# A change to a kernel

A Trainium2 kernel in Tile. Each change is traced through the code before it is run; then its result is given, and at the end why.

## The inputs

From the reference program:

~~~python
D_MODEL = 1024
BATCH = 1
SEQ = 1024
DEPTH = 2
N_Q_A = 8
N_KV_A = 2
HEAD_DIM_A = 64
W_A = N_Q_A * HEAD_DIM_A
W_KV_A = N_KV_A * HEAD_DIM_A
WINDOW = 128
BLOCK = 128
N_HEADS_B = 4
HEAD_DIM_B = 128
W_B = N_HEADS_B * HEAD_DIM_B
N_HEADS_C = 4
DK_C = 128
DV_C = 256
WK_C = N_HEADS_C * DK_C
WV_C = N_HEADS_C * DV_C
GATE_RANK = 16
GATE_TEMP = 16.0
N_MEM = 256
N_HEADS_M = 4
HEAD_DIM_M = 128
W_M = N_HEADS_M * HEAD_DIM_M
CHUNK = 16
EPS = 1e-6
MASK_VALUE = -1e30
MIN_GATE = 1e-30
N_EVEN = (DEPTH + 1) // 2
N_ODD = DEPTH // 2
EVEN_SIZES = (W_A, W_KV_A, W_KV_A, W_A, W_B, W_B, W_B, W_B, W_B, W_M, W_M)
ODD_SIZES = (WK_C, WK_C, WV_C, WV_C, GATE_RANK, GATE_RANK, W_M, W_M)
EVEN_IN = sum(EVEN_SIZES)
ODD_IN = sum(ODD_SIZES)
MIX_EVEN = W_A + W_B + W_M
MIX_ODD = WV_C + W_M
kernel_name = "hybrid_bidir_swa_hgrn2_gla_mem"
_drawn_inputs = setup_inputs
def setup_inputs(seed: int = 0) -> dict:
    key = jax.random.key(seed)
    ks = jax.random.split(key, 18)
    nrm = lambda k, shape, scale: jax.random.normal(k, shape, jnp.float32) * scale
    return {
        "x": nrm(ks[0], (BATCH, SEQ, D_MODEL), 1.0),
        "mem": nrm(ks[1], (BATCH, N_MEM, D_MODEL), 1.0),
        "norm_even": 1.0 + nrm(ks[2], (N_EVEN, D_MODEL), 0.02),
        "w_in_even": nrm(ks[3], (N_EVEN, D_MODEL, EVEN_IN), D_MODEL ** -0.5),
        "sink": nrm(ks[4], (N_EVEN, N_Q_A), 0.5),
        "lb_param": nrm(ks[5], (N_EVEN, 2, W_B), 0.5),
        "hgrn_norm": 1.0 + nrm(ks[6], (N_EVEN, W_B), 0.02),
        "w_out_even": nrm(ks[7], (N_EVEN, MIX_EVEN, D_MODEL), MIX_EVEN ** -0.5),
        "norm_odd": 1.0 + nrm(ks[8], (N_ODD, D_MODEL), 0.02),
        "w_in_odd": nrm(ks[9], (N_ODD, D_MODEL, ODD_IN), D_MODEL ** -0.5),
        "w_gate_up": nrm(ks[10], (N_ODD, 2, GATE_RANK, WK_C), GATE_RANK ** -0.5),
        "b_gate": nrm(ks[11], (N_ODD, 2, WK_C), 0.1),
        "gla_norm": 1.0 + nrm(ks[12], (N_ODD, WV_C), 0.02),
        "w_out_odd": nrm(ks[13], (N_ODD, MIX_ODD, D_MODEL), MIX_ODD ** -0.5),
        "mem_norm": 1.0 + nrm(ks[14], (D_MODEL,), 0.02),
        "w_mem_kv": nrm(ks[15], (DEPTH, D_MODEL, 2 * W_M), D_MODEL ** -0.5),
        "final_norm": 1.0 + nrm(ks[16], (D_MODEL,), 0.02),
    }
def setup_inputs(seed=0):
    import zlib
    import numpy as np
    out = dict(_drawn_inputs(seed))
    spreads = {}
    factors = {'norm_even': 4.539,
     'sink': 8.0,
     'hgrn_norm': 6.768,
     'norm_odd': 3.461,
     'b_gate': 3.184,
     'gla_norm': 6.894,
     'mem_norm': 8.0,
     'final_norm': 2.858}
    for name, (base, spread) in spreads.items():
        noise = np.random.default_rng([zlib.crc32(name.encode()), seed]).standard_normal(out[name].shape)
        drawn = base * np.exp(spread * noise) if base else spread * noise
        out[name] = __import__('jax').numpy.asarray(drawn.astype(out[name].dtype))
    for name, factor in factors.items():
        out[name] = (out[name] * factor).astype(out[name].dtype)
    return out
~~~

## The kernel

This version passes the check below. Parts that the changes do not touch are left out, as marked.

~~~python
import math
from contextlib import ExitStack
import concourse.bass as bass
import concourse.tile as tile
from concourse import mybir
from concourse.masks import make_identity
from concourse._compat import with_exitstack
F32 = mybir.dt.float32
F32R = mybir.dt.float32r
I32 = mybir.dt.int32
AF = mybir.ActivationFunctionType
ALU = mybir.AluOpType
AX = mybir.AxisListType
PSUM = bass.MemoryType.PSUM
P = 128
D = 1024
SEQ = 1024
NT = SEQ // P
KT = D // P
EPS = 1e-6
NMEM = 256
MASK = -1e30
def sub(a, off, dims):
    return bass.AP(tensor=a.tensor, offset=a.offset + off, ap=[a.ap[0]] + [list(d) for d in dims])
def f32(a):
    return a.bitcast(F32)
@with_exitstack
def tile_kernel(ctx, tc, x, mem, norm_even, w_in_even, sink, lb_param, hgrn_norm, w_out_even,
# ... lines 29 to 32 left out
    w_in = [w_in_even[0], w_in_odd[0]]
    w_out = [w_out_even[0], w_out_odd[0]]
    cp = ctx.enter_context(tc.tile_pool(name="cp", bufs=1))
    sb = ctx.enter_context(tc.tile_pool(name="sb", bufs=1))
    pp = ctx.enter_context(tc.tile_pool(name="pp", bufs=1, space=PSUM))
    dp = ctx.enter_context(tc.tile_pool(name="dp", bufs=1, space=bass.MemoryType.DRAM))
    BUFS = dict(hT=4, wr=2, wh=3, wl=3, big=2, t8=3, i4=4, s4=4, ms=3, xi=2, t2=3, sf=4, sm=7, sm5=2, tsm=2)
    PTAG = dict(mm="mm", lv="lv", at="at", so="so", u="lv", kt="at")
    PBUFS = dict(mm=2, lv=2, at=2, so=2)
    n_ = [0]
    def st(shape, tag, dt=F32):
        n_[0] += 1
        return sb.tile(shape, dt, tag=tag, name=f"{tag}_{n_[0]}", bufs=BUFS[tag])
    def pt(tag, shape=(P, 512)):
        n_[0] += 1
        tag = PTAG[tag]
        return pp.tile(list(shape), F32, tag=tag, name=f"p{tag}_{n_[0]}", bufs=PBUFS[tag])
    ident = cp.tile([P, P], F32, name="ident", tag="ident")
    make_identity(nc, ident)
    NV = 52
    vrow = st([NV, P], "t2")
    V_NE, V_NO, V_MN, V_HN, V_GN, V_LB, V_BG = 0, 8, 16, 24, 28, 36, 44
    for off, src, n in ((V_NE, norm_even[0], 8), (V_NO, norm_odd[0], 8), (V_MN, mem_norm, 8),
                        (V_HN, hgrn_norm[0], 4), (V_GN, gla_norm[0], 8)):
# ... lines 57 to 61 left out
    vec = cp.tile([P, NV], F32, name="vec", tag="vec")
    nc.vector.tensor_copy(vec, vps)
    lbv = vec[:, V_LB:V_LB + 8]
    lbt = cp.tile([P, 4, 8], F32, name="lbt", tag="lbt")
# ... lines 66 to 69 left out
    nc.vector.reciprocal(lbx, lbe)
    nc.vector.tensor_tensor(lbe, lbe, lbx, ALU.mult)
    nc.vector.tensor_tensor(lblo, lbe, lbe, ALU.subtract)
    nc.vector.tensor_scalar(lb1, lblo, -1.0, 1.0, ALU.mult, ALU.add)
    mi = cp.tile([P, 2, 32], I32, name="mi", tag="mi")
    nc.gpsimd.iota(mi[:, 0, :], pattern=[[0, 32]], base=0, channel_multiplier=1)
    nc.gpsimd.iota(mi[:, 1, :], pattern=[[1, 32]], base=0, channel_multiplier=0)
    nc.vector.tensor_tensor(mi[:, 0, :], mi[:, 0, :], mi[:, 1, :], ALU.bitwise_xor)
    nc.vector.tensor_scalar(mi[:, 0, :], mi[:, 0, :], 31, None, ALU.bitwise_and)
    masks = {}
    for w in (16, 8, 4, 2, 1):
        m = cp.tile([P, 32], I32, name=f"mask{w}", tag=f"mask{w}")
        if w < 16:
            nc.vector.tensor_scalar(mi[:, 1, :], mi[:, 0, :], float(w), None, ALU.is_ge)
            nc.vector.tensor_scalar(m, mi[:, 0, :], float(2 * w), None, ALU.is_lt)
            nc.vector.tensor_tensor(m, m, mi[:, 1, :], ALU.mult)
        else:
            nc.vector.tensor_scalar(m, mi[:, 0, :], float(w), None, ALU.is_lt)
        masks[w] = m
    qsc = cp.tile([P, 4], F32, name="qsc", tag="qsc")
    nsl = cp.tile([P, 8], F32, name="nsl", tag="nsl")
    skr = cp.tile([P, 8], F32, name="skr", tag="skr")
    sks = cp.tile([P, 8], F32, name="sks", tag="sks")
    nc.gpsimd.dma_start(skr, sink[0:1, :].to_broadcast([P, 8]) if hasattr(sink, "to_broadcast") else sink[0].partition_broadcast(P))
    for h in range(8):
        g, kv = h % 4, h // 4
        nc.gpsimd.memset(qsc[64 * kv:64 * kv + 64, g:g + 1], 0.125 * 2.0 ** (h + 1))
        nc.gpsimd.memset(nsl[:, h:h + 1], -(2.0 ** -(h + 1)))
        nc.vector.tensor_scalar(sks[:, h:h + 1], skr[:, h:h + 1], 2.0 ** (h + 1), None, ALU.mult)
    def rsqrt(ss, n, scale):
        w = st([P, 3, 8], "sm")
        a, y, t = (w[:, i, :n] for i in range(3))
        nc.vector.tensor_scalar(a, ss, scale, EPS, ALU.mult, ALU.add)
        ti = t.bitcast(I32)
        nc.vector.tensor_scalar(ti, a.bitcast(I32), 1, None, ALU.logical_shift_right)
        nc.vector.tensor_scalar(y.bitcast(I32), ti, -1, 0x5F3759DF, ALU.mult, ALU.add)
        for _ in range(3):
            nc.vector.tensor_tensor(t, y, y, ALU.mult)
            nc.vector.scalar_tensor_tensor(t, t, -0.5, a, ALU.mult, ALU.mult)
            nc.vector.scalar_tensor_tensor(y, t, 1.5, y, ALU.add, ALU.mult)
        return y
    def load(dst, src):
        return tc.keep_in_program_order(nc.sync.dma_start(dst, src))
    def half(th):
        return slice(th * 512, th * 512 + 512)
    def split_w(raw, hi, lo):
        nc.scalar.copy(hi, raw)
        nc.vector.tensor_tensor(lo, raw, f32(hi), ALU.subtract)
    def load_fm(w, cols):
        n = sum(c[1] for c in cols)
        raw = st([P, KT, n], "wr")
        o = 0
        for c0, m in cols:
            load(raw[:, :, o:o + m], w[:, c0:c0 + m].rearrange("(k p) c -> p k c", p=P))
            o += m
        hi, lo = st([P, KT, n], "wh", F32R), st([P, KT, n], "wl", F32R)
        split_w(raw, hi, lo)
        return hi, lo, n
    def load_tm(w, c0, n=256):
        r = []
        for kh in range(2):
            raw = st([P, KT // 2, n], "wr")
            load(raw, w[kh * 512:kh * 512 + 512, c0:c0 + n].rearrange("(k p) c -> p k c", p=P))
            hi, lo = st([P, KT // 2, n], "wh", F32R), st([P, KT // 2, n], "wl", F32R)
            split_w(raw, hi, lo)
            r.append((hi, lo))
        return r
    def mm3(ps, items):
        last = len(items) - 1
        for i, (ah, al, bh, bl) in enumerate(items):
            nc.tensor.matmul(ps, ah, bh, start=(i == 0), stop=False)
            nc.tensor.matmul(ps, ah, bl, start=False, stop=False)
            nc.tensor.matmul(ps, al, bh, start=False, stop=(i == last))
    class Unit:
        def __init__(self, load, run):
            self.load, self.run = load, run
    def then(run):
        return Unit(None, run)
    def proj_fm(w, cols, hT, cb):
        box = []
        def run():
            hi, lo, n = box[0]
            for th in range(len(hT)):
                hh, hl = hT[th]
                ps = pt("mm")[:n, :hh.shape[-1]]
                mm3(ps, [(hi[:, k, :], lo[:, k, :], hh[:, k, :], hl[:, k, :]) for k in range(KT)])
                with tc.high_priority():
                    cb(th, ps)
        return Unit(lambda: box.append(load_fm(w, cols)), run)
    def proj_tm(w, c0, hT, cb, n=256, nt=NT):
        box = []
        def run(t0):
            r = box[0]
            for t in range(t0, min(t0 + 4, nt)):
                ps = pt("mm")[:, :n]
                hh, hl = hT[t // 4]
                ts = slice((t % 4) * P, (t % 4) * P + P)
                mm3(ps, [(hh[:, k, ts], hl[:, k, ts], r[k // 4][0][:, k % 4, :], r[k // 4][1][:, k % 4, :])
                         for k in range(KT)])
                with tc.high_priority():
                    cb(t, ps)
        yield Unit(lambda: box.append(load_tm(w, c0, n)), lambda: run(0))
        if nt > 4:
            yield then(lambda: run(4))
    def norm_T(tiles, gv, hh, hl):
        n = len(tiles)
        ss = st([P, 8], "sm")
        xn = []
        for i, xt in enumerate(tiles):
            if i % 2 == 0:
                x2 = st([P, 2, D], "t8")
            xn.append(x2[:, i % 2, :])
            nc.scalar.activation(xn[i], xt, AF.Square, accum_out=ss[:, i:i + 1])
        y = rsqrt(ss[:, :n], n, 1.0 / D)
        for i, xt in enumerate(tiles):
            nc.vector.tensor_scalar(xn[i], xt, y[:, i:i + 1], None, ALU.mult)
        for k in range(KT):
            ps = pt("so")
            for i in range(n):
                nc.tensor.transpose(ps[:, i * P:(i + 1) * P], xn[i][:, k * P:(k + 1) * P], ident)
            pv = ps[:, :n * P]
            g = vec[:, gv + k:gv + k + 1]
            nc.scalar.activation(hh[:, k, :], pv, AF.Identity, scale=g)
            nc.vector.scalar_tensor_tensor(hl[:, k, :], pv, g, f32(hh[:, k, :]), ALU.mult, ALU.subtract)
    def new_hT(l):
        return [tuple(st([P, KT, 512], "hT", F32R) for i in range(2)) for th in range(2)]
    N = SEQ
    def scan(X, f, q, cq, kf, kb, ksum, V, dv, done):
        KF, QB, QF, KB = range(4)
# ... lines 199 to 207 left out
        lv = pt("lv", (P, 256))
        ks = ksum()
# ... lines 210 to 220 left out
        AT = None
# ... lines 222 to 268 left out
        AT = st([P, NT, P], "s4")
# ... lines 270 to 276 left out
        def keysT(sl, g):
            ps = pt("kt")
            for i in range(4):
                c = 4 * g + i
                nc.tensor.transpose(ps[:, i * P:(i + 1) * P], X[:, sl, c * P:(c + 1) * P], ident)
            kT = st([P, 4, P], "t2")
            nc.scalar.copy(kT.rearrange("p c t -> p (c t)"), ps)
            return kT
        nsb = 1024 // dv
        SB = [st([P, nsb, dv], "s4") for _ in range(NT // nsb)]
        def Sb(c):
            return SB[c // nsb][:, c % nsb, :]
        kT = None
        for c in range(NT - 1, 0, -1):
            if c % 4 == 3:
                kT = keysT(KB, c // 4)
            u = pt("u")
            nc.tensor.matmul(u[:, :dv], kT[:, c % 4, :], V(c), start=True, stop=True)
            if c == NT - 1:
                nc.vector.tensor_copy(Sb(c - 1), u[:, :dv])
            else:
                nc.vector.scalar_tensor_tensor(Sb(c - 1), Sb(c), T2[:, 1, c:c + 1], u[:, :dv],
                                               ALU.mult, ALU.add)
        yield
        Sf = None
        no = 512 // dv
        kT = ps = None
        for c in range(NT):
            g, i = c // 4, c % 4
            if i == 0:
                kT = keysT(KF, g)
            if c % no == 0:
                ob = st([P, no, dv], "t2")
                ss = st([P, 8], "sm")
            cs = slice(c * P, (c + 1) * P)
            po = pt("so")
            ops = [(AT[:, c, :], V(c))]
            if c > 0:
                ops.append((X[:, QF, cs], Sf))
            if c < NT - 1:
                ops.append((X[:, QB, cs], Sb(c)))
            for j, (a, b) in enumerate(ops):
                nc.tensor.matmul(po[:, :dv], a, b, start=(j == 0), stop=(j == len(ops) - 1))
            if c < NT - 1:
                u = pt("u")
                nc.tensor.matmul(u[:, :dv], kT[:, i, :], V(c), start=True, stop=True)
                S2 = st([P, dv], "sf")
                if c == 0:
                    nc.vector.tensor_copy(S2, u[:, :dv])
                else:
                    nc.vector.scalar_tensor_tensor(S2, Sf, T2[:, 0, c:c + 1], u[:, :dv], ALU.mult, ALU.add)
                Sf = S2
            oi = c % no
            nc.scalar.activation(ob[:, oi, :], po[:, :dv], AF.Square, accum_out=ss[:, oi:oi + 1])
            nc.scalar.copy(ob[:, oi, :], po[:, :dv])
            if oi == no - 1:
                y = rsqrt(ss[:, :no], no, 1.0 / dv)
                for n in range(no):
                    nc.vector.tensor_scalar(ob[:, n, :], ob[:, n, :], y[:, n:n + 1], None, ALU.mult)
                for j in range(dv // P):
                    ps = pt("kt", (P, no * P))
                    for n in range(no):
                        nc.tensor.transpose(ps[:, n * P:(n + 1) * P], ob[:, n, j * P:(j + 1) * P], ident)
                    done(j, slice((c + 1 - no) * P, (c + 1) * P), ps)
            if c % 2 == 1:
                yield
    def mem_norm_T():
        tiles = []
        for i in range(2):
            mt = st([P, D], "i4")
            load(mt, mem[i * P:(i + 1) * P, :])
            tiles.append(mt)
        mT = st([P, 2, KT, NMEM], "big", F32R)
        norm_T(tiles, V_MN, mT[:, 0], mT[:, 1])
        return mT[:, 0], mT[:, 1]
    def mem_kv(l, mT):
        kvt = st([P, 2, N], "t8")
        for h in range(4):
            yield proj_fm(w_mem_kv[l], [(h * P, P)], [mT],
                          lambda th, ps, h=h: nc.scalar.copy(kvt[:, 0, h * NMEM:(h + 1) * NMEM], ps))
        for j in range(2):
            yield from proj_tm(w_mem_kv[l], 512 + 256 * j, [mT], lambda t, ps, j=j: nc.scalar.copy(
                kvt[:, 1, t * 512 + 256 * j:t * 512 + 256 * j + 256], ps), nt=2)
        yield then(lambda: nc.gpsimd.dma_start(kv_dram[l], kvt))
    def mem_attn(h, qT, kT, vv, dst):
        for th in range(2):
            PT = [st([P, 512], "t2") for _ in range(2)]
            pst = [pt("at") for _ in range(2)]
            for hf in range(2):
                s2 = pt("lv", (P, 2, NMEM))
                for i in range(2):
                    t = 4 * th + 2 * hf + i
                    nc.tensor.matmul(s2[:, i, :], qT[:, t * P:(t + 1) * P], kT[:, h, :], start=True, stop=True)
                nm = st([P, 3, 2], "sm")
                nc.vector.tensor_reduce(nm[:, 0, :], s2, AX.X, ALU.max, negate=True)
                pr = st([P, 2, NMEM], "t2")
                for i in range(2):
                    nc.scalar.activation(pr[:, i, :], s2[:, i, :], AF.Exp, bias=nm[:, 0, i:i + 1],
                                         accum_out=nm[:, 1, i:i + 1])
                nc.vector.reciprocal(nm[:, 2, :], nm[:, 1, :])
                for i in range(2):
                    nc.vector.tensor_scalar(pr[:, i, :], pr[:, i, :], nm[:, 2, i:i + 1], None, ALU.mult)
                for i in range(2):
                    for b in range(2):
                        c0 = (2 * hf + i) * P
                        nc.tensor.transpose(pst[b][:, c0:c0 + P], pr[:, i, b * P:(b + 1) * P], ident)
            nc.scalar.copy(PT[0], pst[0])
            nc.vector.tensor_copy(PT[1], pst[1])
            po = pt("so")
            for b in range(2):
                nc.tensor.matmul(po, vv[:, b, h * P:(h + 1) * P], PT[b], start=(b == 0), stop=(b == 1))
            nc.vector.tensor_copy(dst[:, half(th)], po)
            yield
    def win_bias():
        db = st([P, 384], "t2")
        di = st([P, 384], "t2", I32)
        dm = st([P, 384], "t2")
        nc.gpsimd.iota(di, pattern=[[-1, 384]], base=128, channel_multiplier=1)
        nc.vector.tensor_copy(db, di)
        nc.vector.tensor_scalar(dm, db, -1.0, None, ALU.mult)
        nc.vector.tensor_tensor(db, db, dm, ALU.min)
        nc.vector.tensor_scalar(dm, db, -128.0, MASK, ALU.is_lt, ALU.mult)
        nc.vector.tensor_tensor(db, db, dm, ALU.add)
        return db
    def win_attn(qA, kT, va, dst):
        db = win_bias()
        for qt in range(NT):
            b0, b1 = max(qt - 1, 0), min(qt + 1, NT - 1)
            nk = (b1 - b0 + 1) * P
            d0 = (b0 - qt + 1) * P
            qs = slice(qt * P, (qt + 1) * P)
            sm = st([P, 5, 8], "sm5")
            mx, sums, bia, es, ri = (sm[:, i, :] for i in range(5))
            prs = []
            for kv in range(2):
                ks = slice(64 * kv, 64 * kv + 64)
                pr = [st([P, 2, 384], "s4") for _ in range(2)]
                pr = [pr[g // 2][:, g % 2, :] for g in range(4)]
                prs.append(pr)
                for g in range(4):
                    h = 4 * kv + g
                    s = pt("lv")
                    nc.tensor.matmul(s[:, :nk], qA[g][ks, qs], kT[ks, b0 * P:b0 * P + nk], start=True, stop=True)
                    nc.vector.tensor_tensor_reduce(out=pr[g][:, :nk], in0=s[:, :nk], in1=db[:, d0:d0 + nk], scale=1.0,
                                                   scalar=sks[:, h:h + 1], op0=ALU.add, op1=ALU.max,
                                                   accum_out=mx[:, h:h + 1])
                hs = slice(4 * kv, 4 * kv + 4)
                nc.vector.tensor_tensor(bia[:, hs], mx[:, hs], nsl[:, hs], ALU.mult)
                nc.vector.tensor_tensor(es[:, hs], bia[:, hs], skr[:, hs], ALU.add)
                nc.scalar.activation(es[:, hs], es[:, hs], AF.Exp)
                for g in range(4):
                    h = 4 * kv + g
                    nc.scalar.activation(pr[g][:, :nk], pr[g][:, :nk], AF.Exp, bias=bia[:, h:h + 1],
                                         scale=2.0 ** -(h + 1), accum_out=sums[:, h:h + 1])
                nc.vector.tensor_tensor(ri[:, hs], sums[:, hs], es[:, hs], ALU.add)
                nc.vector.reciprocal(ri[:, hs], ri[:, hs])
                for g in range(4):
                    h = 4 * kv + g
                    nc.vector.tensor_scalar(pr[g][:, :nk], pr[g][:, :nk], ri[:, h:h + 1], None, ALU.mult)
            po = pt("so")
            nb = b1 - b0 + 1
            for kv in range(2):
                for b in range(nb):
                    ps = pt("at")
                    for g in range(4):
                        nc.tensor.transpose(ps[:, g * P:(g + 1) * P], prs[kv][g][:, b * P:(b + 1) * P], ident)
                    PT = st([P, 512], "t2")
                    (nc.scalar.copy if b != 1 else nc.vector.tensor_copy)(PT, ps)
                    nc.tensor.matmul(po[64 * kv:64 * kv + 64, :], va[:, b0 + b, 64 * kv:64 * kv + 64], PT,
                                     start=(b == 0), stop=(b == nb - 1))
            nc.vector.tensor_copy(dst[:, :, qs], po.rearrange("p (g t) -> p g t", g=4))
            yield
    def split_mix(mixes, t):
        ml = []
        for mx in mixes:
            for kh in range(2):
                src = mx[:, 2 * kh:2 * kh + 2, t * P:(t + 1) * P]
                ms = st([P, 2, 2, P], "ms", F32R)
                nc.scalar.copy(ms[:, 0], src)
                nc.vector.tensor_tensor(ms[:, 1], src, f32(ms[:, 0]), ALU.subtract)
                ml.append(ms)
        return ml
    def group_out(load_rows, mix, yout):
        ws = []
        def load_w(nh):
            r = []
            for kh in range(2):
                raw = st([P, 2, 512], "wr")
                load_rows(raw, kh, nh)
                hi, lo = st([P, 2, 512], "wh", F32R), st([P, 2, 512], "wl", F32R)
                split_w(raw, hi, lo)
                r.append((hi, lo))
            ws.append(r)
        def run(nh, t0):
            r = ws[nh]
            for t in range(t0, t0 + 2):
                ml = split_mix([mix], t)
                ps = pt("mm")
                mm3(ps, [(ml[k // 2][:, 0, k % 2, :], ml[k // 2][:, 1, k % 2, :], r[k // 2][0][:, k % 2, :],
                          r[k // 2][1][:, k % 2, :]) for k in range(4)])
                yt = st([P, 512], "xi")
                with tc.high_priority():
                    nc.scalar.copy(yt, ps)
                nc.gpsimd.dma_start(yout(t)[:, nh * 512:nh * 512 + 512], yt)
        loads = {(0, 0): 0, (0, 4): 1}
        for nh in range(2):
            for t0 in range(0, NT, 2):
                w = loads.get((nh, t0))
                yield Unit(None if w is None else lambda w=w: load_w(w), lambda nh=nh, t0=t0: run(nh, t0))
    def last_out(load_rows, mixes, xin, yin, finish):
        tiles = []
# ... lines 488 to 508 left out
    def x_dram(name):
        xs = [dp.tile([P, D], F32, name=f"{name}_{t}", tag=f"{name}_{t}") for t in range(NT)]
        return lambda t: xs[t]
    side = []
# ... lines 513 to 526 left out
    def until(n):
        while done_[0] < n and side_step():
            pass
    def chain(*gs):
        for g in gs:
            yield from g
    def weave(main, k):
        ready = []
        def flush():
            while ready:
                u = ready.pop(0)
                u.run()
                for _ in range(k):
                    side_step()
        for u in main:
            if isinstance(u, int):
                flush()
                until(u)
                continue
            if u.load is not None:
                u.load()
            flush()
            ready.append(u)
        flush()
    def rows_plain(l, r0):
        def fn(raw, kh, nh):
            a = r0 + kh * 256
            load(raw, w_out[l][a:a + 256, nh * 512:nh * 512 + 512].rearrange("(k p) c -> p k c", p=P))
        return fn
    def rows_win(raw, kh, nh):
        for kv in range(2):
            a = 256 * kv + 128 * kh
            load(raw[64 * kv:64 * kv + 64, :, :],
                 w_out[0][a:a + 128, nh * 512:nh * 512 + 512].rearrange("(k p) c -> p k c", p=64))
    def x_tile(t):
        return x[t * P:(t + 1) * P, :]
    def x_norm(hT):
        for th in range(2):
            tiles = []
            for i in range(4):
                xt = st([P, D], "i4")
                load(xt, x_tile(4 * th + i))
                tiles.append(xt)
            norm_T(tiles, V_NE, *hT[th])
            yield
    def gate(l, cols, hT, mix, j):
        def cb(th, ps):
            tmp = st([P, 512], "t2")
            nc.scalar.activation(tmp, ps, AF.Silu)
            ds = mix[0][:, j, half(th)]
            nc.vector.tensor_tensor(ds, ds, tmp, ALU.mult)
        return proj_fm(w_in[l], cols, hT, cb)
    def m_queries(l, hT, c_q, mix):
        kvt = st([P, 2, N], "t8")
        load(kvt, kv_dram[l])
        kT = kvt[:, 0, :].rearrange("p (h s) -> p h s", h=4)
        vv = kvt[:, 1, :].rearrange("p (t c) -> p t c", t=2)
        def attn(h, q):
            if mix[0] is None:
                mix[0] = mix_tile()
            yield from mem_attn(h, q, kT, vv, mix[0][:, h, :])
        for hp in range(2):
            qT = st([P, 2, N], "t8")
            for j in range(2):
                h = 2 * hp + j
                yield proj_fm(w_in[l], [(c_q + h * P, P)], hT, lambda th, ps, q=qT, j=j: nc.scalar.mul(
                    q[:, j, half(th)], ps, 128.0 ** -0.5))
                yield then(lambda h=h, q=qT[:, j, :]: side.append(attn(h, q)))
    def mix_tile():
        return st([P, 4, N], "big")
    O_QA, O_KA, O_GA, O_QB, O_ZF, O_ZB, O_IB, O_GB, O_QM, O_GM = (
        0, 512, 768, 1280, 1792, 2304, 2816, 3328, 3840, 4352)
    W0 = w_in[0]
    hT = new_hT(0)
    kv_dram = [dp.tile([P, 2, N], F32, name=f"kv{l}", tag=f"kv{l}") for l in range(2)]
    mT = mem_norm_T()
    xg = x_norm(hT)
    def start():
        for l in range(2):
            yield then(lambda: next(xg))
            yield from mem_kv(l, mT)
    mixA, mixB, mixM = [None], [None], [None]
    XB = [None]
    def b_head(h, V):
        q, f = st([P, N], "i4"), st([P, 2, N], "t8")
        kr = [st([P, N], "i4") for _ in range(2)]
        yield proj_fm(W0, [(O_QB + h * P, P)], hT, lambda th, ps: nc.scalar.activation(q[:, half(th)], ps, AF.Silu))
        for d, o in ((0, O_ZF), (1, O_ZB)):
            def cb(th, ps, d=d):
                lo, l1 = lblo[:, 4 * d + h:4 * d + h + 1], lb1[:, 4 * d + h:4 * d + h + 1]
                fs = f[:, d, half(th)]
                nc.scalar.activation(fs, ps, AF.Sigmoid)
                nc.scalar.activation(kr[d][:, half(th)], ps, AF.Sigmoid, scale=-1.0)
                nc.vector.tensor_scalar(fs, fs, l1, lo, ALU.mult, ALU.add)
                nc.vector.tensor_scalar(fs, fs, 1e-30, None, ALU.max)
            yield proj_fm(W0, [(o + h * P, P)], hT, cb)
        def fill(d):
            l1 = lb1[:, 4 * d + h:4 * d + h + 1]
            return lambda dst: nc.vector.tensor_scalar(dst, kr[d], l1, None, ALU.mult)
        def ksum():
            k = st([P, N], "s4")
            nc.vector.tensor_tensor(k, XB[0][:, 0, :], XB[0][:, 3, :], ALU.add)
            return k
        def done(j_, cs, ps):
            if mixB[0] is None:
                mixB[0] = mix_tile()
            nc.scalar.activation(mixB[0][:, h, cs], ps, AF.Identity, scale=vec[:, V_HN + h:V_HN + h + 1])
        def go():
            if XB[0] is None:
                XB[0] = st([P, 4, N], "big")
            side.append(scan(XB[0], f, q, 1.0, fill(0), fill(1), ksum, V, P, done))
        yield then(go)
    def even_main():
        for pair in range(2):
            Vt = st([P, NT, 256], "t8")
            yield from proj_tm(W0, O_IB + 256 * pair, hT, lambda t, ps, Vt=Vt: nc.vector.tensor_copy(Vt[:, t, :], ps))
            for j in range(2):
                yield from b_head(2 * pair + j, lambda c, j=j, Vt=Vt: Vt[:, c, 128 * j:128 * j + 128])
        yield 2
        for h in range(2):
            yield gate(0, [(O_GB + h * P, P)], hT, mixB, h)
        kva = st([P, 2, N], "t8")
        kT, va = kva[:, 0, :], kva[:, 1, :].rearrange("p (t c) -> p t c", c=P)
        kps = [None]
        def kv_cb(t, ps):
            nc.scalar.copy(va[:, t, :], ps[:, P:2 * P])
            if t % 4 == 0:
                kps[0] = st([P, 4, P], "t2")
            nc.scalar.copy(kps[0][:, t % 4, :], ps[:, 0:P])
            if t % 4 == 3:
                pk = pt("so")
                for i in range(4):
                    nc.tensor.transpose(pk[:, i * P:(i + 1) * P], kps[0][:, i, :], ident)
                nc.vector.tensor_copy(kT[:, half(t // 4)], pk)
        yield from proj_tm(W0, O_KA, hT, kv_cb)
        qA = []
        for g in range(4):
            qA.append(st([P, N], "i4"))
            yield proj_fm(W0, [(O_QA + g * 64, 64), (O_QA + 256 + g * 64, 64)], hT,
                          lambda th, ps, g=g: nc.scalar.activation(qA[g][:, half(th)], ps, AF.Identity,
                                                                   scale=qsc[:, g:g + 1]))
        yield 4
        for h in range(2, 4):
            yield gate(0, [(O_GB + h * P, P)], hT, mixB, h)
        mixA[0] = mix_tile()
        side.append(win_attn(qA, kT, va, mixA[0]))
        x1 = x_dram("x1")
        yield from group_out(rows_plain(0, 512), mixB[0], x1)
        yield from m_queries(0, hT, O_QM, mixM)
        yield 5
        for g in range(4):
            yield gate(0, [(O_GA + g * 64, 64), (O_GA + 256 + g * 64, 64)], hT, mixA, g)
        for h in range(4):
            yield 6 + h
            yield gate(0, [(O_GM + h * P, P)], hT, mixM, h)
        def finish(t, nh, tiles):
            if nh == 1:
                nc.gpsimd.dma_start(x2(t), tiles[t])
            if nh == 1 and t % 4 == 3:
                th = t // 4
                hT1.append((st([P, KT, 512], "hT", F32R), st([P, KT, 512], "hT", F32R)))
                norm_T(tiles[4 * th:4 * th + 4], V_NO, *hT1[th])
        yield then(lambda: last_out([rows_win, rows_plain(0, 1024)], [mixA[0], mixM[0]], x_tile, x1, finish))
    hT1 = []
    x2 = x_dram("x2")
    weave(chain(start(), even_main()), 3)
    O_QC, O_KC, O_VC, O_GC, O_R, O_QM1, O_GM1 = 0, 512, 1024, 2048, 3072, 3104, 3616
    W1 = w_in[1]
    wgr, wg = st([32, 2, 512], "s4"), st([P, 2, 512], "i4", F32R)
    nc.gpsimd.memset(wgr, 0.0)
    for d in range(2):
        nc.gpsimd.dma_start(wgr[16 * d:16 * d + 16, d, :], w_gate_up[0, d])
# ... lines 699 to 704 left out
        raw, wr = st([P, KT, 32], "t2"), st([P, KT, 64], "t2", F32R)
        def ld():
            load(raw, W1[:, O_R:O_R + 32].rearrange("(k p) c -> p k c", p=P))
            nc.scalar.copy(wr[:, :, 0:32], raw)
            nc.vector.tensor_tensor(wr[:, :, 32:64], raw, f32(wr[:, :, 0:32]), ALU.subtract)
# ... lines 710 to 722 left out
    XC = [None]
    mixC = [[None], [None]]
    mixM1 = [None]
    def c_head(h):
# ... lines 727 to 749 left out
        yield from proj_tm(W1, O_VC + 256 * h, hT1, lambda t, ps: nc.vector.tensor_copy(Vt[:, t, :], ps))
        def done(j, cs, ps):
            mix = mixC[h // 2]
            if mix[0] is None:
                mix[0] = mix_tile()
            gn = vec[:, V_GN + 2 * h + j:V_GN + 2 * h + j + 1]
            nc.scalar.activation(mix[0][:, 2 * (h % 2) + j, cs], ps, AF.Identity, scale=gn)
        def go():
            if XC[0] is None:
                XC[0] = st([P, 4, N], "big")
            side.append(scan(XC[0], f, q, 0.5, lambda dst: nc.scalar.copy(dst, k), lambda dst: nc.scalar.copy(dst, k),
                             lambda: k, lambda c: Vt[:, c, :], 256, done))
        yield then(go)
    n0 = done_[0] + (cur[0] is not None) + len(side)
    def c_gates(h):
        for j in range(2):
            yield gate(1, [(O_GC + h * 256 + j * P, P)], hT1, mixC[h // 2], 2 * (h % 2) + j)
# ... lines 767 to 787 left out
        def finish(t, nh, tiles):
            xt, hs = tiles[t], half(nh)
            if nh == 0:
                junk = st([P, 512], "t2")
                nc.scalar.activation(junk, xt[:, hs], AF.Square, accum_out=sq[0][:, 0, t:t + 1])
                return
            xn = st([P, D], "t8")
            nc.scalar.activation(xn[:, hs], xt[:, hs], AF.Square, accum_out=sq[1][:, 0, t:t + 1])
            nc.vector.tensor_tensor(sq[1][:, 1, t:t + 1], sq[0][:, 0, t:t + 1], sq[1][:, 0, t:t + 1], ALU.add)
            y = rsqrt(sq[1][:, 1, t:t + 1], 1, 1.0 / D)
            for i in range(2):
                hs = half(i)
                nc.vector.scalar_tensor_tensor(xn[:, hs], xt[:, hs], y[:, 0:1], fn[:, hs], ALU.mult, ALU.mult)
                nc.sync.dma_start(out[t * P:(t + 1) * P, hs], xn[:, hs])
        yield then(lambda: last_out([rows_plain(1, 512), rows_plain(1, 1024)], [mixC[1][0], mixM1[0]], x2, x3, finish))
    weave(odd_main(), 3)
_INS = ['x', 'mem', 'norm_even', 'w_in_even', 'sink', 'lb_param', 'hgrn_norm', 'w_out_even', 'norm_odd', 'w_in_odd',
        'w_gate_up', 'b_gate', 'gla_norm', 'w_out_odd', 'mem_norm', 'w_mem_kv', 'final_norm']
_OUTS = [((1, 1024, 1024), 'float32')]
def kernel(**inputs):
# ... lines 808 to 814 left out
    for name in _INS:
        a = _np.ascontiguousarray(inputs[name])
        arrays[f"in_{name}_dram"] = a
        args.append(nc.dram_tensor(f"in_{name}_dram", a.shape, _mybir.dt.from_np(a.dtype), kind="ExternalInput").ap())
    for i, (shape, dtype) in enumerate(_OUTS):
        dt = _mybir.dt.from_np(_np.dtype(dtype))
        args.append(nc.dram_tensor(f"out_{i}_dram", shape, dt, kind="ExternalOutput").ap())
# ... lines 822 to 826 left out
~~~

## The check

Each version is built for the chip and then run in the instruction-level simulator with its race detector on. The run must end, and the outputs must be finite and agree with the reference within bounds. A version can fail by a data race, a semaphore race, a deadlock, NaN or inf, wrong values, a read of memory that it has not written, or a refusal by the build. The simulator fills memory that was never written with NaN and refuses most reads of bytes that still belong to an earlier tile. Tile gives a tile its slot at its first write; tiles of one tag take their slots in the order in which the code first writes them, while other ready work may be reordered; a deadlock over slots is found when the kernel is built.

## Change 1, to the kernel above

~~~diff
--- before.py
+++ after.py
@@ -86,14 +86,11 @@
         else:
             nc.vector.tensor_scalar(m, mi[:, 0, :], float(w), None, ALU.is_lt)
         masks[w] = m
-    qsc = cp.tile([P, 4], F32, name="qsc", tag="qsc")
     nsl = cp.tile([P, 8], F32, name="nsl", tag="nsl")
     skr = cp.tile([P, 8], F32, name="skr", tag="skr")
     sks = cp.tile([P, 8], F32, name="sks", tag="sks")
     nc.gpsimd.dma_start(skr, sink[0:1, :].to_broadcast([P, 8]) if hasattr(sink, "to_broadcast") else sink[0].partition_broadcast(P))
     for h in range(8):
-        g, kv = h % 4, h // 4
-        nc.gpsimd.memset(qsc[64 * kv:64 * kv + 64, g:g + 1], 0.125 * 2.0 ** (h + 1))
         nc.gpsimd.memset(nsl[:, h:h + 1], -(2.0 ** -(h + 1)))
         nc.vector.tensor_scalar(sks[:, h:h + 1], skr[:, h:h + 1], 2.0 ** (h + 1), None, ALU.mult)
     def rsqrt(ss, n, scale):
@@ -300,7 +297,8 @@
         yield
         Sf = None
         no = 512 // dv
-        kT = ps = None
+        kT = None
+        late = []
         for c in range(NT):
             g, i = c // 4, c % 4
             if i == 0:
@@ -329,17 +327,22 @@
             oi = c % no
             nc.scalar.activation(ob[:, oi, :], po[:, :dv], AF.Square, accum_out=ss[:, oi:oi + 1])
             nc.scalar.copy(ob[:, oi, :], po[:, :dv])
+            if late and c % no == 0:
+                late.pop()()
             if oi == no - 1:
                 y = rsqrt(ss[:, :no], no, 1.0 / dv)
                 for n in range(no):
                     nc.vector.tensor_scalar(ob[:, n, :], ob[:, n, :], y[:, n:n + 1], None, ALU.mult)
-                for j in range(dv // P):
-                    ps = pt("kt", (P, no * P))
-                    for n in range(no):
-                        nc.tensor.transpose(ps[:, n * P:(n + 1) * P], ob[:, n, j * P:(j + 1) * P], ident)
-                    done(j, slice((c + 1 - no) * P, (c + 1) * P), ps)
+                def out_T(ob=ob, c=c):
+                    for j in range(dv // P):
+                        ps = pt("kt", (P, no * P))
+                        for n in range(no):
+                            nc.tensor.transpose(ps[:, n * P:(n + 1) * P], ob[:, n, j * P:(j + 1) * P], ident)
+                        done(j, slice((c + 1 - no) * P, (c + 1) * P), ps)
+                late.append(out_T)
             if c % 2 == 1:
                 yield
+        late.pop()()
     def mem_norm_T():
         tiles = []
         for i in range(2):
@@ -350,23 +353,29 @@
         norm_T(tiles, V_MN, mT[:, 0], mT[:, 1])
         return mT[:, 0], mT[:, 1]
     def mem_kv(l, mT):
-        kvt = st([P, 2, N], "t8")
+        kh, kl = st([P, 2, N], "t8", F32R), st([P, 2, N], "t8", F32R)
+        def put(i, c, ps):
+            nc.scalar.copy(kh[:, i, c], ps)
+            nc.vector.tensor_tensor(kl[:, i, c], ps, f32(kh[:, i, c]), ALU.subtract)
         for h in range(4):
             yield proj_fm(w_mem_kv[l], [(h * P, P)], [mT],
-                          lambda th, ps, h=h: nc.scalar.copy(kvt[:, 0, h * NMEM:(h + 1) * NMEM], ps))
+                          lambda th, ps, h=h: put(0, slice(h * NMEM, (h + 1) * NMEM), ps))
         for j in range(2):
-            yield from proj_tm(w_mem_kv[l], 512 + 256 * j, [mT], lambda t, ps, j=j: nc.scalar.copy(
-                kvt[:, 1, t * 512 + 256 * j:t * 512 + 256 * j + 256], ps), nt=2)
-        yield then(lambda: nc.gpsimd.dma_start(kv_dram[l], kvt))
-    def mem_attn(h, qT, kT, vv, dst):
+            yield from proj_tm(w_mem_kv[l], 512 + 256 * j, [mT], lambda t, ps, j=j: put(
+                1, slice(t * 512 + 256 * j, t * 512 + 256 * j + 256), ps), nt=2)
+        def store():
+            nc.gpsimd.dma_start(kv_dram[l][0], f32(kh))
+            nc.gpsimd.dma_start(kv_dram[l][1], f32(kl))
+        yield then(store)
+    def mem_attn(h, q, kT, vv, dst):
         for th in range(2):
-            PT = [st([P, 512], "t2") for _ in range(2)]
             pst = [pt("at") for _ in range(2)]
             for hf in range(2):
                 s2 = pt("lv", (P, 2, NMEM))
                 for i in range(2):
                     t = 4 * th + 2 * hf + i
-                    nc.tensor.matmul(s2[:, i, :], qT[:, t * P:(t + 1) * P], kT[:, h, :], start=True, stop=True)
+                    ts = slice(t * P, (t + 1) * P)
+                    mm3(s2[:, i, :], [(q[0][:, ts], q[1][:, ts], kT[0][:, h, :], kT[1][:, h, :])])
                 nm = st([P, 3, 2], "sm")
                 nc.vector.tensor_reduce(nm[:, 0, :], s2, AX.X, ALU.max, negate=True)
                 pr = st([P, 2, NMEM], "t2")
@@ -380,12 +389,17 @@
                     for b in range(2):
                         c0 = (2 * hf + i) * P
                         nc.tensor.transpose(pst[b][:, c0:c0 + P], pr[:, i, b * P:(b + 1) * P], ident)
-            nc.scalar.copy(PT[0], pst[0])
-            nc.vector.tensor_copy(PT[1], pst[1])
             po = pt("so")
+            hs = slice(h * P, (h + 1) * P)
             for b in range(2):
-                nc.tensor.matmul(po, vv[:, b, h * P:(h + 1) * P], PT[b], start=(b == 0), stop=(b == 1))
-            nc.vector.tensor_copy(dst[:, half(th)], po)
+                ph, pl = st([P, 512], "s4", F32R), st([P, 512], "s4", F32R)
+                nc.scalar.copy(ph, pst[b])
+                nc.vector.tensor_tensor(pl, pst[b], f32(ph), ALU.subtract)
+                vh, vl = vv[0][:, b, hs], vv[1][:, b, hs]
+                nc.tensor.matmul(po, vh, ph, start=(b == 0), stop=False)
+                nc.tensor.matmul(po, vl, ph, start=False, stop=False)
+                nc.tensor.matmul(po, vh, pl, start=False, stop=(b == 1))
+            nc.scalar.copy(dst[:, half(th)], po)
             yield
     def win_bias():
         db = st([P, 384], "t2")
@@ -398,53 +412,50 @@
         nc.vector.tensor_scalar(dm, db, -128.0, MASK, ALU.is_lt, ALU.mult)
         nc.vector.tensor_tensor(db, db, dm, ALU.add)
         return db
-    def win_attn(qA, kT, va, dst):
+    def win_attn(kv, qs_, kh, kl, va, dst):
         db = win_bias()
+        ks = slice(64 * kv, 64 * kv + 64)
+        hs = slice(4 * kv, 4 * kv + 4)
         for qt in range(NT):
             b0, b1 = max(qt - 1, 0), min(qt + 1, NT - 1)
-            nk = (b1 - b0 + 1) * P
+            nb = b1 - b0 + 1
+            nk = nb * P
             d0 = (b0 - qt + 1) * P
             qs = slice(qt * P, (qt + 1) * P)
-            sm = st([P, 5, 8], "sm5")
+            kk = slice(b0 * P, b0 * P + nk)
+            sm = st([P, 5, 4], "sm5")
             mx, sums, bia, es, ri = (sm[:, i, :] for i in range(5))
-            prs = []
-            for kv in range(2):
-                ks = slice(64 * kv, 64 * kv + 64)
-                pr = [st([P, 2, 384], "s4") for _ in range(2)]
-                pr = [pr[g // 2][:, g % 2, :] for g in range(4)]
-                prs.append(pr)
+            pr = [st([P, 2, 384], "s4") for _ in range(2)]
+            pr = [pr[g // 2][:, g % 2, :] for g in range(4)]
+            for g in range(4):
+                h = 4 * kv + g
+                s = pt("lv")[:, :nk]
+                nc.tensor.matmul(s, qs_[g][:, qs], kh[:, kk], start=True, stop=False)
+                nc.tensor.matmul(s, qs_[g][ks, qs], kl[ks, kk], start=False, stop=True)
+                nc.vector.tensor_tensor_reduce(out=pr[g][:, :nk], in0=s, in1=db[:, d0:d0 + nk], scale=1.0,
+                                               scalar=sks[:, h:h + 1], op0=ALU.add, op1=ALU.max,
+                                               accum_out=mx[:, g:g + 1])
+            nc.vector.tensor_tensor(bia, mx, nsl[:, hs], ALU.mult)
+            nc.vector.tensor_tensor(es, bia, skr[:, hs], ALU.add)
+            nc.scalar.activation(es, es, AF.Exp)
+            for g in range(4):
+                nc.scalar.activation(pr[g][:, :nk], pr[g][:, :nk], AF.Exp, bias=bia[:, g:g + 1],
+                                     scale=2.0 ** -(4 * kv + g + 1), accum_out=sums[:, g:g + 1])
+            nc.vector.tensor_tensor(ri, sums, es, ALU.add)
+            nc.vector.reciprocal(ri, ri)
+            for g in range(4):
+                nc.vector.tensor_scalar(pr[g][:, :nk], pr[g][:, :nk], ri[:, g:g + 1], None, ALU.mult)
+            po = pt("so", (P, 256))
+            for b in range(nb):
+                ps = pt("at")
                 for g in range(4):
-                    h = 4 * kv + g
-                    s = pt("lv")
-                    nc.tensor.matmul(s[:, :nk], qA[g][ks, qs], kT[ks, b0 * P:b0 * P + nk], start=True, stop=True)
-                    nc.vector.tensor_tensor_reduce(out=pr[g][:, :nk], in0=s[:, :nk], in1=db[:, d0:d0 + nk], scale=1.0,
-                                                   scalar=sks[:, h:h + 1], op0=ALU.add, op1=ALU.max,
-                                                   accum_out=mx[:, h:h + 1])
-                hs = slice(4 * kv, 4 * kv + 4)
-                nc.vector.tensor_tensor(bia[:, hs], mx[:, hs], nsl[:, hs], ALU.mult)
-                nc.vector.tensor_tensor(es[:, hs], bia[:, hs], skr[:, hs], ALU.add)
-                nc.scalar.activation(es[:, hs], es[:, hs], AF.Exp)
-                for g in range(4):
-                    h = 4 * kv + g
-                    nc.scalar.activation(pr[g][:, :nk], pr[g][:, :nk], AF.Exp, bias=bia[:, h:h + 1],
-                                         scale=2.0 ** -(h + 1), accum_out=sums[:, h:h + 1])
-                nc.vector.tensor_tensor(ri[:, hs], sums[:, hs], es[:, hs], ALU.add)
-                nc.vector.reciprocal(ri[:, hs], ri[:, hs])
-                for g in range(4):
-                    h = 4 * kv + g
-                    nc.vector.tensor_scalar(pr[g][:, :nk], pr[g][:, :nk], ri[:, h:h + 1], None, ALU.mult)
-            po = pt("so")
-            nb = b1 - b0 + 1
-            for kv in range(2):
-                for b in range(nb):
-                    ps = pt("at")
-                    for g in range(4):
-                        nc.tensor.transpose(ps[:, g * P:(g + 1) * P], prs[kv][g][:, b * P:(b + 1) * P], ident)
-                    PT = st([P, 512], "t2")
-                    (nc.scalar.copy if b != 1 else nc.vector.tensor_copy)(PT, ps)
-                    nc.tensor.matmul(po[64 * kv:64 * kv + 64, :], va[:, b0 + b, 64 * kv:64 * kv + 64], PT,
+                    nc.tensor.transpose(ps[:, g * P:(g + 1) * P], pr[g][:, b * P:(b + 1) * P], ident)
+                PT = st([P, 512], "t2")
+                (nc.scalar.copy if b != 1 else nc.vector.tensor_copy)(PT, ps)
+                for i in range(2):
+                    nc.tensor.matmul(po[64 * i:64 * i + 64, :], va[:, b0 + b, ks], PT[:, 256 * i:256 * i + 256],
                                      start=(b == 0), stop=(b == nb - 1))
-            nc.vector.tensor_copy(dst[:, :, qs], po.rearrange("p (g t) -> p g t", g=4))
+            nc.scalar.copy(dst[:, :, qs], po.rearrange("p (g t) -> p g t", g=2))
             yield
     def split_mix(mixes, t):
         ml = []
@@ -452,8 +463,9 @@
             for kh in range(2):
                 src = mx[:, 2 * kh:2 * kh + 2, t * P:(t + 1) * P]
                 ms = st([P, 2, 2, P], "ms", F32R)
-                nc.scalar.copy(ms[:, 0], src)
-                nc.vector.tensor_tensor(ms[:, 1], src, f32(ms[:, 0]), ALU.subtract)
+                with tc.high_priority():
+                    nc.scalar.copy(ms[:, 0], src)
+                    nc.vector.tensor_tensor(ms[:, 1], src, f32(ms[:, 0]), ALU.subtract)
                 ml.append(ms)
         return ml
     def group_out(load_rows, mix, yout):
@@ -554,9 +566,9 @@
             load(raw, w_out[l][a:a + 256, nh * 512:nh * 512 + 512].rearrange("(k p) c -> p k c", p=P))
         return fn
     def rows_win(raw, kh, nh):
-        for kv in range(2):
-            a = 256 * kv + 128 * kh
-            load(raw[64 * kv:64 * kv + 64, :, :],
+        for i in range(2):
+            a = 256 * kh + 128 * i
+            load(raw[64 * i:64 * i + 64, :, :],
                  w_out[0][a:a + 128, nh * 512:nh * 512 + 512].rearrange("(k p) c -> p k c", p=64))
     def x_tile(t):
         return x[t * P:(t + 1) * P, :]
@@ -577,28 +589,30 @@
             nc.vector.tensor_tensor(ds, ds, tmp, ALU.mult)
         return proj_fm(w_in[l], cols, hT, cb)
     def m_queries(l, hT, c_q, mix):
-        kvt = st([P, 2, N], "t8")
-        load(kvt, kv_dram[l])
-        kT = kvt[:, 0, :].rearrange("p (h s) -> p h s", h=4)
-        vv = kvt[:, 1, :].rearrange("p (t c) -> p t c", t=2)
+        kv = [st([P, 2, N], "t8", F32R) for _ in range(2)]
+        for i in range(2):
+            load(f32(kv[i]), kv_dram[l][i])
+        kT = [t[:, 0, :].rearrange("p (h s) -> p h s", h=4) for t in kv]
+        vv = [t[:, 1, :].rearrange("p (t c) -> p t c", t=2) for t in kv]
         def attn(h, q):
             if mix[0] is None:
                 mix[0] = mix_tile()
             yield from mem_attn(h, q, kT, vv, mix[0][:, h, :])
-        for hp in range(2):
-            qT = st([P, 2, N], "t8")
-            for j in range(2):
-                h = 2 * hp + j
-                yield proj_fm(w_in[l], [(c_q + h * P, P)], hT, lambda th, ps, q=qT, j=j: nc.scalar.mul(
-                    q[:, j, half(th)], ps, 128.0 ** -0.5))
-                yield then(lambda h=h, q=qT[:, j, :]: side.append(attn(h, q)))
+        for h in range(4):
+            q = [st([P, N], "i4", F32R) for _ in range(2)]
+            def cb(th, ps, q=q):
+                hs = half(th)
+                nc.scalar.mul(q[0][:, hs], ps, 128.0 ** -0.5)
+                nc.vector.scalar_tensor_tensor(q[1][:, hs], ps, 128.0 ** -0.5, f32(q[0][:, hs]), ALU.mult, ALU.subtract)
+            yield proj_fm(w_in[l], [(c_q + h * P, P)], hT, cb)
+            yield then(lambda h=h, q=q: side.append(attn(h, q)))
     def mix_tile():
         return st([P, 4, N], "big")
     O_QA, O_KA, O_GA, O_QB, O_ZF, O_ZB, O_IB, O_GB, O_QM, O_GM = (
         0, 512, 768, 1280, 1792, 2304, 2816, 3328, 3840, 4352)
     W0 = w_in[0]
     hT = new_hT(0)
-    kv_dram = [dp.tile([P, 2, N], F32, name=f"kv{l}", tag=f"kv{l}") for l in range(2)]
+    kv_dram = [[dp.tile([P, 2, N], F32, name=f"kv{l}_{i}", tag=f"kv{l}_{i}") for i in range(2)] for l in range(2)]
     mT = mem_norm_T()
     xg = x_norm(hT)
     def start():
@@ -645,39 +659,73 @@
         yield 2
         for h in range(2):
             yield gate(0, [(O_GB + h * P, P)], hT, mixB, h)
-        kva = st([P, 2, N], "t8")
-        kT, va = kva[:, 0, :], kva[:, 1, :].rearrange("p (t c) -> p t c", c=P)
-        kps = [None]
-        def kv_cb(t, ps):
-            nc.scalar.copy(va[:, t, :], ps[:, P:2 * P])
-            if t % 4 == 0:
-                kps[0] = st([P, 4, P], "t2")
-            nc.scalar.copy(kps[0][:, t % 4, :], ps[:, 0:P])
-            if t % 4 == 3:
+        kvA = st([P, NT, 2 * P], "t8")
+        yield from proj_tm(W0, O_KA, hT, lambda t, ps: nc.scalar.copy(kvA[:, t, :], ps))
+        keys = []
+        def split_keys():
+            kh, kl = st([P, 2, N], "t8", F32R), st([P, N], "t8", F32R)
+            keys.extend([kh, kl])
+            for th in range(2):
                 pk = pt("so")
                 for i in range(4):
-                    nc.tensor.transpose(pk[:, i * P:(i + 1) * P], kps[0][:, i, :], ident)
-                nc.vector.tensor_copy(kT[:, half(t // 4)], pk)
-        yield from proj_tm(W0, O_KA, hT, kv_cb)
-        qA = []
-        for g in range(4):
-            qA.append(st([P, N], "i4"))
-            yield proj_fm(W0, [(O_QA + g * 64, 64), (O_QA + 256 + g * 64, 64)], hT,
-                          lambda th, ps, g=g: nc.scalar.activation(qA[g][:, half(th)], ps, AF.Identity,
-                                                                   scale=qsc[:, g:g + 1]))
+                    nc.tensor.transpose(pk[:, i * P:(i + 1) * P], kvA[:, 4 * th + i, 0:P], ident)
+                ts = half(th)
+                for kv in range(2):
+                    r, o = slice(64 * kv, 64 * kv + 64), slice(64 - 64 * kv, 128 - 64 * kv)
+                    nc.scalar.copy(kh[r, kv, ts], pk[r, :])
+                    nc.scalar.copy(kh[o, kv, ts], pk[r, :])
+                    nc.vector.tensor_tensor(kl[r, ts], pk[r, :], f32(kh[r, kv, ts]), ALU.subtract)
+        def q_group(kv):
+            qs_ = []
+            for p in range(2):
+                qp = [st([P, N], "i4", F32R) for _ in range(2)]
+                qs_ += qp
+                def cb(th, ps, p=p, qp=qp):
+                    ts = half(th)
+                    r, o = slice(64 * kv, 64 * kv + 64), slice(64 - 64 * kv, 128 - 64 * kv)
+                    for j in range(2):
+                        sc = 0.125 * 2.0 ** (4 * kv + 2 * p + j + 1)
+                        a = slice(64 * j, 64 * j + 64)
+                        nc.scalar.mul(qp[j][r, ts], ps[a, :], sc)
+                        if j == kv:
+                            h_ = f32(qp[j][r, ts])
+                        else:
+                            tmp = st([P, 512], "t2", F32R)
+                            nc.scalar.mul(tmp[a, :], ps[a, :], sc)
+                            h_ = f32(tmp[a, :])
+                        nc.vector.scalar_tensor_tensor(qp[j][o, ts], ps[a, :], sc, h_, ALU.mult, ALU.subtract)
+                yield proj_fm(W0, [(O_QA + 256 * kv + 128 * p, P)], hT, cb)
+            def go():
+                if mixA[0] is None:
+                    mixA[0] = mix_tile()
+                side.append(win_attn(kv, qs_, keys[0][:, kv, :], keys[1], kvA[:, :, P:2 * P], mixA[0][:, 2 * kv:2 * kv + 2, :]))
+            return then(go)
+        def gate_A(kv):
+            for i in range(2):
+                c = O_GA + 256 * kv + 64 * i
+                yield gate(0, [(c, 64), (c + 128, 64)], hT, mixA, 2 * kv + i)
+        x1 = x_dram("x1")
+        win0 = yield from q_group(0)
+        yield 3
+        yield gate(0, [(O_GB + 2 * P, P)], hT, mixB, 2)
         yield 4
-        for h in range(2, 4):
-            yield gate(0, [(O_GB + h * P, P)], hT, mixB, h)
-        mixA[0] = mix_tile()
-        side.append(win_attn(qA, kT, va, mixA[0]))
-        x1 = x_dram("x1")
-        yield from group_out(rows_plain(0, 512), mixB[0], x1)
-        yield from m_queries(0, hT, O_QM, mixM)
+        yield then(split_keys)
+        yield win0
+        yield gate(0, [(O_GB + 3 * P, P)], hT, mixB, 3)
+        outB = group_out(rows_plain(0, 512), mixB[0], x1)
+        yield from (next(outB) for _ in range(4))
         yield 5
-        for g in range(4):
-            yield gate(0, [(O_GA + g * 64, 64), (O_GA + 256 + g * 64, 64)], hT, mixA, g)
+        win1 = yield from q_group(1)
+        yield win1
+        yield from outB
+        yield from gate_A(0)
+        yield 6
+        mq = m_queries(0, hT, O_QM, mixM)
+        yield from (next(mq) for _ in range(4))
+        yield from gate_A(1)
+        yield from mq
         for h in range(4):
-            yield 6 + h
+            yield 7 + h
             yield gate(0, [(O_GM + h * P, P)], hT, mixM, h)
         def finish(t, nh, tiles):
             if nh == 1:
~~~

### Trace

**Step 1, the hunks.**
- Setup: `qsc` and its memsets go; `nsl`, `skr`, `sks` stay.
- `scan`: output transposes move into `out_T`, kept in `late`; tags t2 (3 slots) and PSUM "at" (2).
- `mem_kv`: one t8 tile becomes `kh`, `kl` in F32R, stored to two DRAM tiles.
- `mem_attn`: split operands, `mm3` for scores, `ph`/`pl` in tag s4 (4 slots).
- `win_attn`: one kv group per call; `po` is (P, 256); `sm5` is [P,5,4].
- `split_mix`: high priority. `rows_win`: new row order.
- `m_queries`: two t8 loads, q pairs in i4 (4 slots).
- `even_main`: `kvA`, `split_keys`, `q_group`, `gate_A`, new waits 3 to 10.

**Step 2, setup.** Does a read of `qsc` survive? Its only printed reader was the qA lambda, which is removed too. The scale now is `0.125 * 2.0 ** (4 * kv + 2 * p + j + 1)`, the same number for h = 4kv+2p+j.

**Step 3, `late`.** With dv=128, no=4: c=3 appends `out_T` for ob0 and yields; at c=4 `keysT` writes kT1, ob1 gets its copy, then `late.pop()()` transposes ob0. Live in t2: kT1, ob0, ob1, three of three; kT0's last reader was the c=3 `u` matmul. The defaults `ob=ob, c=c` bind c=3, so the slice is 0..512. At c=7 ob1 is appended and the final `late.pop()()` after the loop runs it. With dv=256, no=2: c=2 pops the c=1 closure, c=4 pops c=3, c=6 pops c=5, the end pops c=7; at c=4 live are kT1, ob of c=3 and the new ob. The list never holds two. A main-side `tmp` in t2 is read by its own callback. `side_step` is left out, but the printed `until` counts finished generators, and the last `out_T` runs before the generator ends.

**Step 4, memory keys.** `put` writes columns h·256 for i=0, and t·512+256j for i=1: h=0..3 covers 0..1023, (t,j) covers 0..1023. Both halves are full before `store`. t8: `norm_T` of `next(xg)` takes two tiles, then kh and kl; the store unit is flushed before the second `next(xg)`, so its tiles wait only on that DMA. Each DRAM tile is [P,2,N] with F32 views on both sides, so nothing casts on the sync queue, which the Trainium skill's DMA page would forbid. Does reading the reloaded tile as F32R break a rule? The bytes were written as F32R before the store. Whether a builder objects to a DMA through `f32(kv[i])` feeding an F32R matmul, the Trainium skill does not say; it remains a small risk.

**Step 5, `mem_attn`.** s2 is one bank. i=0 completes three matmuls, then i=1 starts; its start clears only bits, and i=0 takes no further accumulation. `po`: b=0 starts once, five more add, b=1 stops. Values: qh·kh + qh·kl + ql·kh, likewise vh·ph + vl·ph + vh·pl. s4 needs four tiles per th, four slots; the next th reuses them after the matmuls. The two "at" banks are read by ScalarE then VectorE, one tensor, serialized by Tile.

**Step 6, `split_keys` and `q_group`.** kv=0: r=0:64, o=64:128. `kh[r,0]` and `kh[o,0]` both take pk[0:64]; kv=1 fills both halves of index 1. `kl[r]` covers rows 0:64 and 64:128. Every byte of kh and kl is written.
For q, kv=0, p=0, j=0: a=0:64, hi goes to rows 0:64, lo to 64:128 using `qp[0][r]`, which starts at a. j=1: a=64:128, hi to 0:64, `tmp[64:128]` supplies the subtrahend, lo to 64:128. kv=1, j=0: a=0:64, hi to 64:128, lo to 0:64. Each subtraction has one PSUM and one SBUF tensor input, aligned at a, so the two-SBUF-input quadrant hazard does not arise.
Scores: 128 rows give (qhi+qlo)·khi, then `qs_[g][ks, qs]` with `kl[ks, kk]` adds qhi·klo. Correct.

**Step 7, the two array shapes in one bank.** The first matmul uses 128 rows, the second 64 rows starting at 64·kv. Can they collide? The skill's PSUM page measures the collision between different row tiles of one tiling mode; here a full-array matmul is followed by a row tile, and these share array rows. The TensorE page states that MATMULs start and end in program order. Both outputs span M=128, so the accumulate bits match.

**Step 8, output layout.** PT column g·128+t; i=0 takes g=0,1 and i=1 takes g=2,3. So mixA row 64i+d, index 2kv+gg holds head 4kv+2i+gg. `rows_win` takes a=256kh+128i, k picks +64: head 4kh+2i+k. `gate_A`: columns of heads 4kv+i and 4kv+2+i at index 2kv+i. All three agree. The two po halves lie in different quadrants, so both `start` flags are independent.

**Step 9, slots in `even_main`.** i4: head 3 holds q and two kr, and q_group(0) wants four. A waiting writer deadlocks only if the releasing reads depend on it or on work queued behind it; scan 3 needs no further i4 tile printed, and head 3's projections are already written. The "mm" banks held by the waiting callbacks are not used by the printed part of scan. t8: kvA, kh, kl are three after `yield 4`, when Vt is finished. big: XB and mixB, then mixA after XB's last read, mixM after `yield from outB`. wh: both `load_w` calls are in the first four outB units; two wh stay held, and q_group(1) moves through the third.
Counts: scans 4, win0 5, win1 6, memory heads 7..10, matching `yield 7 + h`. `next(outB)` and `next(mq)` draw four of eight units, so neither runs dry.

**Step 10, second layer.** `m_queries(1, ...)` is called from left-out lines. It now holds two t8 and four i4 tiles; h=2 waits for `attn` of h=0, whose printed body allocates s4, t2, sm, lv, at, so and a mix tile, no i4. No printed cycle. The interplay with the unseen tiles of `c_head` stays open.

**Step 11, weighing.** No fault was followed to its end. The riskiest new access is kh read over all 128 rows; `nc.scalar.copy(kh[o, kv, ts], pk[r, :])` closes it. Residual risks are slot cycles in the second layer, then a builder check on the reloaded F32R data. The forecast is a pass.

Verdict before the run: it passes the check (chance of passing: 75 in 100).

### Result

The version passed the check.

## Why change 1 passed

A near version deadlocked:

~~~text
DeadlockException: Deadlock detected!
Tile i4_541_4501 (needed by I-4596, InstActivation from kernel.py::692) is waiting for a slot of tag 'i4' of pool 'sb' (bufs=4); all of that tag's slots are held by i4_456_3842, i4_457_3843, i4_536_4493, i4_537_4494.
Tile pmm_604_4829 (needed by I-4830, InstMatmult from kernel.py::137) is waiting for a slot of tag 'mm' of pool 'pp' (bufs=2); all of that tag's slots are held by pmm_550_4571, pmm_552_4602.
Tile wh_654_5076 (needed by I-5078, InstTensorCopy from kernel.py::113) is waiting for a slot of tag 'wh' of pool 'sb' (bufs=3); all of that tag's slots are held by wh_555_4635, wh_602_4825, wh_651_5070.
[cut]
~~~

From that version to this one:

~~~diff
--- before.py
+++ after.py
@@ -660,23 +660,20 @@
         for h in range(2):
             yield gate(0, [(O_GB + h * P, P)], hT, mixB, h)
-        ka, kb = st([P, 2, N], "t8", F32R), st([P, N], "i4", F32R)
-        va = st([P, NT, P], "i4")
-        kps = [None]
-        def kv_cb(t, ps):
-            nc.scalar.copy(va[:, t, :], ps[:, P:2 * P])
-            if t % 4 == 0:
-                kps[0] = st([P, 4, P], "t2")
-            nc.scalar.copy(kps[0][:, t % 4, :], ps[:, 0:P])
-            if t % 4 == 3:
+        kvA = st([P, NT, 2 * P], "t8")
+        yield from proj_tm(W0, O_KA, hT, lambda t, ps: nc.scalar.copy(kvA[:, t, :], ps))
+        keys = []
+        def split_keys():
+            kh, kl = st([P, 2, N], "t8", F32R), st([P, N], "t8", F32R)
+            keys.extend([kh, kl])
+            for th in range(2):
                 pk = pt("so")
                 for i in range(4):
-                    nc.tensor.transpose(pk[:, i * P:(i + 1) * P], kps[0][:, i, :], ident)
-                ts = half(t // 4)
+                    nc.tensor.transpose(pk[:, i * P:(i + 1) * P], kvA[:, 4 * th + i, 0:P], ident)
+                ts = half(th)
                 for kv in range(2):
                     r, o = slice(64 * kv, 64 * kv + 64), slice(64 - 64 * kv, 128 - 64 * kv)
-                    nc.scalar.copy(ka[r, kv, ts], pk[r, :])
-                    nc.vector.tensor_copy(ka[o, kv, ts], pk[r, :])
-                    nc.vector.tensor_tensor(kb[r, ts], pk[r, :], f32(ka[r, kv, ts]), ALU.subtract)
-        yield from proj_tm(W0, O_KA, hT, kv_cb)
+                    nc.scalar.copy(kh[r, kv, ts], pk[r, :])
+                    nc.scalar.copy(kh[o, kv, ts], pk[r, :])
+                    nc.vector.tensor_tensor(kl[r, ts], pk[r, :], f32(kh[r, kv, ts]), ALU.subtract)
         def q_group(kv):
             qs_ = []
@@ -702,6 +699,6 @@
                 if mixA[0] is None:
                     mixA[0] = mix_tile()
-                side.append(win_attn(kv, qs_, ka[:, kv, :], kb, va, mixA[0][:, 2 * kv:2 * kv + 2, :]))
-            yield then(go)
+                side.append(win_attn(kv, qs_, keys[0][:, kv, :], keys[1], kvA[:, :, P:2 * P], mixA[0][:, 2 * kv:2 * kv + 2, :]))
+            return then(go)
         def gate_A(kv):
             for i in range(2):
@@ -709,12 +706,16 @@
                 yield gate(0, [(c, 64), (c + 128, 64)], hT, mixA, 2 * kv + i)
         x1 = x_dram("x1")
+        win0 = yield from q_group(0)
+        yield 3
+        yield gate(0, [(O_GB + 2 * P, P)], hT, mixB, 2)
         yield 4
-        yield from q_group(0)
-        for h in range(2, 4):
-            yield gate(0, [(O_GB + h * P, P)], hT, mixB, h)
+        yield then(split_keys)
+        yield win0
+        yield gate(0, [(O_GB + 3 * P, P)], hT, mixB, 3)
         outB = group_out(rows_plain(0, 512), mixB[0], x1)
         yield from (next(outB) for _ in range(4))
         yield 5
-        yield from q_group(1)
+        win1 = yield from q_group(1)
+        yield win1
         yield from outB
         yield from gate_A(0)
~~~

The passing version could most easily have broken over the four slots of `i4`. `q_group` makes two pairs, so its four q tiles fill that tag, and `win_attn` reads all of them. Nothing else that `win_attn` reads may sit in `i4`. The lines `kvA = st([P, NT, 2 * P], "t8")` and `kh, kl = st([P, 2, N], "t8", F32R), st([P, N], "t8", F32R)` ensure this. `yield then(split_keys)` follows `yield 4`, so the last `Vt` is finished and kvA, kh and kl are the three `t8` tiles.

The near version made `kb` and `va` in `i4`. The message lists i4_456 and i4_457 as holders, consecutive numbers that match `kb` and `va` (likely), plus i4_536 and i4_537, the first q pair (likely). i4_541, likely the third q tile, has no slot. `kb` and `va` are released only after `win_attn`, which needs that tile: a cycle. The `mm` and `wh` waits are likely queued behind it.

The rule comes from `i4=4` in the code and from the message. The build stopped, so no program existed.

On a chip. No chip run of this version is shown, and a pass in the simulator leaves that open.

The trace in hindsight. Step 9 decided it: it counted "q_group(0) wants four" against `i4` and put kvA, kh and kl in `t8`. It did not say that this placement is what keeps `i4` free of long-lived keys and values. Step 9's claim that scan needs no further `i4` tile, and step 10 on the second layer, rested partly on left-out lines of scan and c_head. The pass settles, for this build and simulator, the doubt on the reloaded F32R data in step 4 and the second-layer slot cycle in step 10.

To carry over. When a change splits operands into more tiles, count per tag the tiles that must be live together for one consumer, including keys and values kept until it ends, and check that the sum fits `bufs` before that consumer can run.
